# A change to a kernel

A Trainium2 kernel in Tile. Each change is traced through the code before it is run; then its result is given, and at the end why.

## The inputs

From the reference program:

~~~python
D_MODEL = 1024
BATCH = 1
SEQ = 512
DEPTH = 1
DEC_BATCH = 8
DEC_SEQ = 1
PAST_LEN = 1024
PAGE_SIZE = 128
N_HEADS = 8
HEAD_DIM = 64
KV_HEADS = 2
GQA_GROUP = N_HEADS // KV_HEADS
D_ATTN = N_HEADS * HEAD_DIM
D_CONV = D_MODEL - D_ATTN
D_KV = KV_HEADS * HEAD_DIM
CMP_BLOCK = 32
CMP_STRIDE = 16
CMP_RATIO = CMP_BLOCK // CMP_STRIDE
CMP_HIDDEN = HEAD_DIM
SLC_BLOCK = 64
SLC_TOPN = 16
N_LOCAL_BLOCKS = 2
WINDOW = 512
FORCED_SCORE = 1e4
CONV_WIDTH = 31
N_EXPERT_GROUPS = 4
EXPERTS_PER_GROUP = 8
N_EXPERTS = N_EXPERT_GROUPS * EXPERTS_PER_GROUP
D_EXPERT = 256
MOE_TOPK = 2
Q_BLOCK = 128
EPS = 1e-6
NEG_INF = -1e30
D_IN = D_ATTN + 6 * D_KV + 3 * N_HEADS + 2 * D_CONV
kernel_name = 'hymba_nsa_conformer_hmoe_step'
~~~

The reference program's inputs, by name, type and shape:

~~~text
x_prompt: float32 [1, 512, 1024]
x_sample: float32 [8, 1, 1024]
cache_cmp_kv: float32 [1, 80, 128, 2, 2, 64]
cache_slc_kv: float32 [1, 80, 128, 2, 2, 64]
state_win_kv: float32 [1, 8, 512, 2, 2, 64]
state_conv: float32 [1, 8, 30, 512]
page_table: int32 [8, 8]
c_prompt: float32 [1, 1024]
c_sample: float32 [8, 1024]
norm1_g: float32 [1, 1024]
w_ada: float32 [1, 1024, 6144]
b_ada: float32 [1, 6144]
w_in: float32 [1, 1024, 2328]
w_cmp1: float32 [1, 2, 32, 64, 64]
pos_cmp: float32 [1, 2, 32, 64]
w_cmp2: float32 [1, 2, 64, 64]
w_dw: float32 [1, 31, 512]
b_dw: float32 [1, 512]
conv_ln_g: float32 [1, 512]
conv_ln_b: float32 [1, 512]
g_attn_out: float32 [1, 512]
g_conv_out: float32 [1, 512]
w_out: float32 [1, 1024, 1024]
norm2_g: float32 [1, 1024]
w_group: float32 [1, 1024, 4]
b_group: float32 [1, 4]
w_router: float32 [1, 1024, 32]
b_router: float32 [1, 32]
w_gate: float32 [1, 32, 1024, 256]
w_up: float32 [1, 32, 1024, 256]
w_down: float32 [1, 32, 256, 1024]
final_g: float32 [1024]
~~~

## The kernel

This version passes the check below. Parts that the changes do not touch are left out, as marked.

~~~python
from contextlib import ExitStack
import ml_dtypes
import numpy as np
import concourse.bass as bass
import concourse.tile as tile
from concourse import mybir
F32 = mybir.dt.float32
BF16 = mybir.dt.bfloat16
F32R = mybir.dt.float32r
I32 = mybir.dt.int32
AF = mybir.ActivationFunctionType
ALU = mybir.AluOpType
AX = mybir.AxisListType
# ... lines 14 to 17 left out
SEQ, D, NB, DH, NE, DE = 512, 1024, 8, 64, 32, 256
NT = SEQ + NB
CAP = 64
NF = 6
# ... lines 22 to 34 left out
WOC, WOI, FI = 2, 3, (0, 0, 0, 0)
QUEUE = "wsC sq C wsA gw new r0 r1 r2 r3"
FILL = (3, 0, 4, 5, 7, 1, 2, 2, 0, 19, 12, 1, 1, 3, 2, 1, 0, 0, 9, 2, 2, 0, 3, 2, 2, 1, 1, 4, 2, 0, 6, 3, 0, 0, 0, 1, 5, 2, 1, 0, 3, 3, 2, 1, 2, 1, 10)
PRE = (7, 2, 5)
HV = 4
OV0 = NE + HV
MAXX = 16
NBLK = OV0 + MAXX
BIG = 8192.0
PW = 8 * 264
NPAGE = 21
CVS = 512
UP = 5
# ... lines 48 to 103 left out
def layout(x):
# ... lines 105 to 111 left out
    def quarters(rows, m=32):
# ... lines 113 to 120 left out
    wd = x["w_dw"][0].reshape(31, 4, 128).transpose(2, 0, 1).reshape(128, 124)
# ... lines 122 to 149 left out
    for nm, k in (("WG", "w_gate"), ("WU", "w_up")):
# ... lines 151 to 160 left out
def body(tc, I, O, dbg=lambda *a: None):
    nc = tc.nc
    es = ExitStack()
    def pool(name, bufs=1, **kw):
        return es.enter_context(tc.tile_pool(name=name, bufs=bufs, **kw))
    V, S, G, PE, SP = nc.vector, nc.scalar, nc.gpsimd, nc.tensor, nc.sync
    cp = pool("cp")
    pg = pool("pg", NPAGE)
    e2 = pool("e2", 2)
    ps = pool("ps", 2, space=PSUM)
    dr = pool("dr", space=DRAM)
    def page(name, w=2048):
        t = pg.tile([128, PW], F32, tag="E", name=name)
        return t[:, :w]
    def small(name, n=256):
        return e2.tile([128, 264], F32, tag="a1", bufs=6, name=name)[:, :n]
    def mid(name, n=512):
        return e2.tile([128, 512], F32, tag="b2", bufs=4, name=name)[:, :n]
    def acc(name, shape=(128, 512)):
        return ps.tile(list(shape), F32, tag="A", bufs=4, name=name)
    def tps(name, shape=(128, 512)):
        return ps.tile(list(shape), F32, tag="T", bufs=2, name=name)
    def lng(name, shape=(128, 512)):
        return ps.tile(list(shape), F32, tag="O", bufs=2, name=name)
    turn = [0]
    mark = {}
    def evac(out, in_, scale=None, eng=None):
        if eng is None:
            eng = "VS"[turn[0] % 2]
            turn[0] += 1
        if eng == "S":
            mark["S"] = S.activation(out, in_, AF.Copy, scale=1.0 if scale is None else scale)
        elif scale is None:
            mark["V"] = V.tensor_copy(out, in_)
        else:
            mark["V"] = V.tensor_scalar(out, in_, scale, None, op0=ALU.mult)
    def carve(t):
        at = [0]
# ... lines 199 to 207 left out
    CI = cp.tile([128, _EARLY], F32, name="CI")
# ... lines 209 to 219 left out
    def K(name):
        if name in _ROFF:
            a, n, half_ = _ROFF[name]
            return RC[:, a:a + n].bitcast(BF16) if half_ else RC[:, a:a + n]
        a, n = _OFF[name]
        return (CI if name == "pio" else CA)[:, a:a + n]
    ident, sel = CI[:, 0:128], CI[:, 128:256]
# ... lines 227 to 230 left out
    def load_raw(kind, pr, hs=(0, 1)):
        for h in hs:
            t = page(f"{kind}{pr}{h}")
            g = G.indirect_dma_start(out=t, out_offset=None, in_=I[kind],
                                     in_offset=bass.IndirectOffsetOnAxis(ap=cidx[:, pr, h:h + 1], axis=0))
# ... lines 236 to 240 left out
    def early(what, k):
# ... lines 242 to 250 left out
        elif what == "I":
            nm, src, n = INS[k]
# ... lines 253 to 264 left out
    INS = [("wkv0", lambda: I["WKV"][0], 264)] + [(f"wi{k}", lambda k=k: I["WI"][k], 256) for k in (1, 0, 3, 2)]
# ... lines 266 to 279 left out
    c4, g1q, bada = take(256), take(256), take(1536)
# ... lines 281 to 296 left out
    class Comp:
# ... lines 298 to 300 left out
        def flip(self, h, sp, R):
            n, b = self.n, self.base(h)
            if sp == 0:
                self.T[h] = (page("cTs") if n == 128 else mid("cTp")).rearrange("p (c s k n) -> p c s k n", c=2, s=4, k=2)
            for c in range(2):
                p = tps("cT", (128, 4, n))
                for j in range(4):
                    s8, k = 2 * sp + j // 2, j % 2
                    PE.transpose(p[:, j, :], R[b:b + n, c, k, 2 * s8:2 * s8 + 2, :], ident[b:b + n, b:b + n])
                evac(self.T[h][:, c, 2 * sp:2 * sp + 2].rearrange("p s k n -> p (s k) n"), p, eng=None if n == 128 else "S")
# ... lines 311 to 326 left out
    def reorder(pr, h):
        R = page("cR").rearrange("p (c k s d) -> p c k s d", c=2, k=2, s=8)
# ... lines 329 to 352 left out
        S.activation(th4, c4, AF.Tanh, scale=0.5)
        cs4 = small("cs4")
        V.scalar_tensor_tensor(cs4, th4, 1.0, c4, op0=ALU.add, op1=ALU.mult)
        V.transpose(cT.rearrange("p c q -> p (c q)"), cs4)
    hTp = [[page(f"h{nm}{j}", PW)[:, :4 * NT].rearrange("p (c t) -> p c t", c=4).bitcast(F32R) for j in range(2)] for nm in "TL"]
# ... lines 358 to 398 left out
    for j in range(len(units) + 2):
        if j < len(units):
            pr, h, sp = units[j]
            ahead_to(EN + 1 + int(EV * j))
            if sp == 0:
                R = reorder(pr, h)
            comps[pr].flip(h, sp, R)
        if j == 1:
            pb = tps("pb", (128, 1))
# ... lines 408 to 442 left out
        V.tensor_tensor(lo, full, hi, op=ALU.subtract)
    def input_tile(i):
        for hh in range(2):
            p = tps("xT")
# ... lines 447 to 450 left out
            for j in range(4):
                c = 4 * hh + j
                o, s_ = full[:, 128 * j:128 * j + 128], p[:, 128 * j:128 * j + 128]
# ... lines 454 to 458 left out
    def quarter_rstd(out, x, scale, eps):
        jk = small("jks")
        st = e2.tile([128, 2], F32, name="st", tag="st")
        S.activation(jk, x, AF.Square, accum_out=st[:, 0:1])
# ... lines 463 to 469 left out
    c4 = carve(cp.tile([128, 512], F32, name="c4", tag="c4"))
    wdwh = c4(124).rearrange("p (k b) -> p k b", b=4)
    with tc.issue_after(mark["V"].ins):
        V.tensor_scalar(wdwh, wdw, 0.5, None, op0=ALU.mult)
# ... lines 474 to 497 left out
    def conv(blk):
# ... lines 499 to 502 left out
        for k in range(29, -1, -1):
            s_ = 30 - k
# ... lines 505 to 519 left out
        V.tensor_tensor(sT_, sT_, wk.unsqueeze(2).to_broadcast([128, 4, 8, 30]), op=ALU.mult)
        V.tensor_reduce(ys, sT_, axis=AX.X, op=ALU.add)
# ... lines 522 to 535 left out
    def fold(sq, eng, out=None):
# ... lines 537 to 542 left out
        PE.matmul(p, sq, one, start=True, stop=True)
        rsq(ra[:, j, i:i + 1], p, 1.0 / 512, EPS if j == 0 else 4 * EPS, 1)
    on = c4(128)
# ... lines 546 to 666 left out
    V.tensor_scalar(gate, gate, 0.5, 0.5, op0=ALU.mult, op1=ALU.add)
# ... lines 668 to 687 left out
    for g in range(4):
# ... lines 689 to 697 left out
        if g == AG:
            plus_one_times(4, g2q)
            mrow = dr.tile([4, 1024], F32, name="mrow")
# ... lines 701 to 713 left out
    for pr in range(4):
# ... lines 715 to 730 left out
    def softmax(P, gcol):
        st = e2.tile([128, 4], F32, name="sst", tag="sst", bufs=4)
        V.tensor_reduce(st[:, 0:1], P, axis=AX.X, op=ALU.max, negate=True)
        S.activation(P, P, AF.Exp, bias=st[:, 0:1], accum_out=st[:, 1:2])
# ... lines 735 to 741 left out
        for pr in range(4):
# ... lines 743 to 745 left out
        V.tensor_scalar(Pc, Pc, rc_, None, op0=ALU.mult)
# ... lines 747 to 772 left out
        V.tensor_reduce(gs, ghm, axis=AX.X, op=ALU.add)
        V.tensor_scalar(gs, gs, 0.5, 0.5, op0=ALU.mult, op1=ALU.add)
    def scores_new():
        psn = acc("psn", (128, 64))
        for pr in range(4):
# ... lines 778 to 780 left out
    def mix_compressed():
        V.tensor_scalar(Pc, Pc, gs[:, 0:1], None, op0=ALU.mult)
        pcT = tps("pcT", (128, 128))
        PE.transpose(pcT, Pc, ident)
        PcT = mid("PcT", 128)
        evac(PcT, pcT)
        for pr in range(4):
# ... lines 788 to 793 left out
    def router_weights():
        t = small("A2t")
# ... lines 796 to 798 left out
        pbw = acc("pbw", (128, 36))
        for c in range(8):
            PE.matmul(pbw, B2T[:, 32 * c + 8:32 * c + 9].to_broadcast([128, 128]), wrg[:, c, :], start=(c == 0), stop=(c == 7))
        V.tensor_tensor(bw, pbw, b36, op=ALU.add)
    def compressed_prompt():
        V.memset(kcbd, 0.0)
        pk = acc("pkp", (128, 32))
# ... lines 806 to 809 left out
        pvv = acc("pvp", (32, 128))
        for k in range(2):
            PE.matmul(pvv[:, 64 * k:64 * k + 64], hidp[64:128, k, :], w2[64:128], start=True, stop=True)
        evac(Vcp, pvv, 0.5, "S")
    def keys_turned(br):
        p = tps("kTp")
        for i in range(4):
            PE.transpose(p[:, 128 * i:128 * i + 128], kv12[:, br, i, 0:128], ident)
        evac(KF[:, br], p)
# ... lines 819 to 821 left out
    def scores(kind, n, mask, noff):
        P = page("Ps", 2056) if kind == "SLC" else Pwin
        todo = []
        def close():
            sb, pr, kT, pS = todo.pop(0)
            PE.matmul(pS[32 * pr:32 * pr + 32, :], qb[:, pr, :], kT, start=True, stop=True)
            if pr == 3:
                V.tensor_tensor(P[:, 512 * sb:512 * sb + 512].rearrange("p (s c) -> p s c", s=4), pS.rearrange("p (s c) -> p s c", s=4),
                                mask.unsqueeze(1).to_broadcast([128, 4, 128]), op=ALU.add)
        for sb in range(n // 4):
            pS = acc("pS")
            for pr in range(4):
                pT = tps("pT")
                for j in range(4):
                    PE.transpose(pT[:, 128 * j:128 * j + 128], row(kind, pr, 4 * sb + j)[:, 0].rearrange("p k d -> p (k d)"), ident)
                kT = mid("kT")
                evac(kT, pT, None, kte.pop(0))
                todo.append((sb, pr, kT, pS))
# ... lines 840 to 845 left out
        V.tensor_tensor(P[:, w:w + 8], sn[:, noff:noff + 8], K("mnew"), op=ALU.add)
# ... lines 847 to 852 left out
    def mix(kind, P, n):
        for sb in range(n // 4):
            pT = tps("pT")
            for j in range(4):
                o = 512 * sb + 128 * j
                PE.transpose(pT[:, 128 * j:128 * j + 128], P[:, o:o + 128], ident)
            PT = mid("PT").rearrange("p (a b) -> p a b", a=4)
            evac(PT.rearrange("p a b -> p (a b)"), pT)
# ... lines 861 to 864 left out
    T = dict(spread=spread, im=block_scores, sel=selection, gn=gates_new, sn=scores_new, mc=mix_compressed, c0=lambda: chunks(0),
             c1=lambda: chunks(1), rw=router_weights, cp=compressed_prompt, k0=lambda: keys_turned(0), k1=lambda: keys_turned(1),
             n=normed, n0=lambda: normed_block(0), n1=lambda: normed_block(1), n2=lambda: normed_block(2), n3=lambda: normed_block(3),
             nq=normed_square, cs=conv_stats)
    plan = [p.split() for p in PLAN.split(",")]
    assert sorted(sum(plan, [])) == sorted(T)
    def steps():
        for nm in plan.pop(0) if plan else ():
            T[nm]()
# ... lines 874 to 879 left out
    Pwn = scores("WIN", 8, K("mown"), 32)
# ... lines 881 to 887 left out
    pnT = tps("pnT", (128, 128))
    PE.transpose(pnT, Pn, ident)
    PnT = mid("PnT", 128)
    evac(PnT, pnT)
    for pr in range(4):
        PE.matmul(po[32 * pr:32 * pr + 32, :], PnT[:, 32 * pr:32 * pr + 32], kvs[:, 128:256], start=False, stop=True)
    nw = O[8][0].rearrange("b (n s) c k d -> b n s (c k d)", s=8)
    for pr in range(4):
        t = raw["WIN", pr].rearrange("p s c k d -> p s (c k d)")
        SP.dma_start(nw[2 * pr:2 * pr + 2, :, 0:7].rearrange("b n s f -> (b n) s f"), t[:, 1:8])
        for b in range(2):
            SP.dma_start(nw[2 * pr + b, 0:63, 7], t[64 * b + 1:64 * b + 64, 0])
    osb = mid("osb", 128)
    evac(osb, po)
    poT = tps("poT", (128, 128))
    PE.transpose(poT, osb, ident)
    oTr, oTs = (c4(128).rearrange("p (g b) -> p g b", g=4) for _ in range(2))
# ... lines 905 to 910 left out
    V.tensor_tensor(oTs[:, :, 0:8], oTr[:, :, 0:8], gat.unsqueeze(2).to_broadcast([128, 4, 8]), op=ALU.mult)
    dbg("oTr", oTr)
    wo = {}
    def load_wo(*js):
        for j in js:
            t = page(f"wo{j}")
            SP.dma_start(t, I["WO"][j])
            wo[j] = t.rearrange("p (g n) -> p g n", g=4)
    ahead = {j: [] for j in range(NF)}
    def fetch(n):
        for j in range(NF):
            while n and len(ahead[j]) < 3:
                nm, b = ("WG", "WU", "WD")[len(ahead[j])], NE - NF + j
                t = page(f"{nm}{j}")
                SP.dma_start(t, I[nm][128 * b:128 * b + 128])
                ahead[j].append(t)
                n -= 1
    idb = cp.tile([128, 128], BF16, name="idb")
    cmb = cp.tile([128, 128], BF16, name="cmb")
    with tc.issue_after(mark["V"].ins):
        V.tensor_copy(idb, ident)
        V.tensor_copy(cmb, K("cm"))
    oTp = qT
    half = lambda t, j: t[:, 1024 * j:1024 * j + 1024]
    hrow = dr.tile([NT, 1024], F32, name="hrow")
    xrow = dr.tile([SEQ, 1024], F32, name="xrow")
    yrow = dr.tile([4 * NT, 512], F32, name="yrow")
# ... lines 938 to 940 left out
    with tc.issue_after(mark["V"].ins):
# ... lines 942 to 944 left out
    def out_new(j):
        pq = acc(("wsA", "wsC")[j], (128, 256))
# ... lines 947 to 954 left out
        evac(pqs[:, j], pq)
        yield
    def conv_out():
        for n in range(2):
            for i in range(4):
# ... lines 960 to 964 left out
                cx, xh = mid("cx"), x1[i][:, 512 * n:512 * n + 512]
# ... lines 966 to 969 left out
    QS = [page(f"QS{k}").bitcast(F32R).rearrange("p (g t) -> p g t", g=4) for k in range(2)]
    KS = page("KS").bitcast(F32R).rearrange("p (k r t) -> p k r t", k=2, r=2)
    KL = page("KL").bitcast(F32R)[:, 0:1024].rearrange("p (r t) -> p r t", r=2)
    V.tensor_copy(KT, KF[:, :, 0:128])
    ends = [(slice(64 * k, 64 * k + 64), slice(64 - 64 * k, 128 - 64 * k)) for k in range(2)]
    for br in range(2):
        for k, (r, r_) in enumerate(ends):
            S.activation(KS[r, k, br], KF[r, br], AF.Copy)
            S.activation(KS[r_, k, br], KF[r, br], AF.Copy)
        for k, (r, r_) in enumerate(ends):
            V.tensor_tensor(KL[r, br], KF[r, br], KS[r, k, br], op=ALU.subtract)
    def split_q(i):
        t = slice(128 * i, 128 * i + 128)
        for k, (r, r_) in enumerate(ends):
# ... lines 984 to 988 left out
    rt = page("rt", PW)
    take = carve(rt)
    def box(*d, half_=False):
        n = int(np.prod(d))
        t = take((n + 1) // 2).bitcast(BF16)[:, :n] if half_ else take(n)
        nm = "abcd"[:len(d)]
        return t.rearrange(f"p ({' '.join(nm)}) -> p {' '.join(nm)}", **dict(zip(nm, d))) if len(d) > 1 else t
    lg = box(5, 36)
    le, eq, eb = (e2.tile([128, 2, 32], F32, name=nm, bufs=1) for nm in ("le", "eq", "eb"))
    OH = box(5, 2, 32, half_=True)
    Cb = box(5, 32, half_=True)
    rk = box(3, 10)
    t8 = box(2, 8)
    sel3 = box(10, 3)
    kk = box(10)
    sm = box(8, 5)
    Rs = box(5, 2, 128, half_=True)
    BO = box(3, 10, NBLK, half_=True)
    BS = box(2, 10, NF, half_=True)
    msr = box(2, NF)
    gix = cp.tile([128, NBLK // 2], I32, name="gix")
    OH3 = BO.rearrange("p f a b -> p (f a b)")[:, :960].rearrange("p (a b c) -> p a b c", a=10, b=3)
    onb = cp.tile([128, 128], BF16, name="onb")
    plg, pps = {}, {}
    def route_start():
        G.memset(onb, 1.0)
        V.memset(lg[:, 4], 0.0)
    order = [4, 0, 1, 2, 3]
    def first(out, x, n, m, s_):
        V.tensor_reduce(m, x, axis=AX.X, op=ALU.max)
        t = eq[:, 0, :n]
        V.scalar_tensor_tensor(t, x, m, K("rev")[:, :n], op0=ALU.is_equal, op1=ALU.mult)
        V.tensor_reduce(s_, t, axis=AX.X, op=ALU.max)
        if out is not None:
            V.tensor_scalar(out, t, s_, None, op0=ALU.is_equal)
    def choose(i):
# ... lines 1025 to 1031 left out
        ng = eb[:, 0, 0:4]
        V.tensor_scalar(ng, eq[:, 0, :4], v(7), NEG, op0=ALU.not_equal, op1=ALU.mult)
        x, x2 = le[:, 0], le[:, 1]
        V.tensor_tensor(x.rearrange("p (g e) -> p g e", g=4), lg[:, i, 4:36].rearrange("p (g e) -> p g e", g=4),
                        ng.unsqueeze(2).to_broadcast([128, 4, 8]), op=ALU.add)
        first(OH[:, i, 0], x, 32, v(1), v(7))
        V.scalar_tensor_tensor(x2, OH[:, i, 0], 3 * NEG, x, op0=ALU.mult, op1=ALU.add)
        first(OH[:, i, 1], x2, 32, v(2), v(7))
        if i == 4:
            V.tensor_scalar(OH[:, 4], OH[:, 4], K("valid"), None, op0=ALU.mult)
        V.tensor_tensor(Cb[:, i], OH[:, i, 0], OH[:, i, 1], op=ALU.add)
        if i in (2, 3):
            static_part(i)
        pps[i] = tps("pps", (128, 32))
        before = order[:order.index(i)]
        for n, a in enumerate(before):
            PE.matmul(pps[i], onb, Cb[:, a, :], start=(n == 0), stop=False)
        PE.matmul(pps[i], K("trl"), Cb[:, i, :], start=(not before), stop=True)
    def place(i):
        m = eb
        V.tensor_tensor(m, OH[:, i], pps[i].unsqueeze(1).to_broadcast([128, 2, 32]), op=ALU.mult)
        r, k, r_ = rk[:, 0, 2 * i:2 * i + 2], kk[:, 2 * i:2 * i + 2], rk[:, 1, 2 * i:2 * i + 2]
        V.tensor_reduce(r, m, axis=AX.X, op=ALU.add)
        V.tensor_tensor(t8, r.unsqueeze(2).to_broadcast([128, 2, 8]), K("thr").unsqueeze(1).to_broadcast([128, 2, 8]), op=ALU.is_ge)
        V.tensor_reduce(k, t8, axis=AX.X, op=ALU.add)
        V.scalar_tensor_tensor(r_, k, -64.0, r, op0=ALU.mult, op1=ALU.add)
        for j in range(2):
            V.tensor_scalar(Rs[:, i, j], K("slot"), r_[:, j:j + 1], None, op0=ALU.is_equal)
        s3 = sel3[:, 2 * i:2 * i + 2]
        V.tensor_scalar(s3[:, :, 0], k, 0.0, None, op0=ALU.is_equal)
        V.tensor_scalar(s3[:, :, 1], k, 1.0, None, op0=ALU.is_equal)
        V.tensor_scalar(s3[:, :, 2], k, 2.0, -1.0, op0=ALU.is_ge, op1=ALU.mult)
        V.tensor_tensor(OH3[:, 2 * i:2 * i + 2], OH[:, i].unsqueeze(2).to_broadcast([128, 2, 3, 32]),
                        s3.unsqueeze(3).to_broadcast([128, 2, 3, 32]), op=ALU.mult)
        if i not in (2, 3):
            static_part(i)
        V.scalar_tensor_tensor(k, k, -1.0, s3[:, :, 2], op0=ALU.mult, op1=ALU.mult)
        if i == 4:
            V.tensor_scalar(k, k, K("inv"), None, op0=ALU.add)
    def static_rows():
        P_ = slice(NE - NF, NE)
        RsF = small("RsF").bitcast(BF16).rearrange("p (i j s) -> p i j s", i=2, j=2)
        r, m = rk[:, 2, 4:8].rearrange("p (i j) -> p i j", j=2), msr
        for i in (2, 3):
            V.tensor_tensor(m, OH[:, i, :, P_], pps[i][:, P_].unsqueeze(1).to_broadcast([128, 2, NF]), op=ALU.mult)
            V.tensor_reduce(r[:, i - 2], m, axis=AX.X, op=ALU.add)
            for j in range(2):
                V.tensor_scalar(RsF[:, i - 2, j], K("slot"), r[:, i - 2, j:j + 1], None, op0=ALU.is_equal)
        pf = acc("pf", (128, NF))
        for n, i in enumerate(order):
# ... lines 1082 to 1088 stand in the diff
        gather(0)
    def static_part(i):
        P_ = slice(NE - NF, NE)
        o = OH[:, i, :, P_] if i in (2, 3) else OH3[:, 2 * i:2 * i + 2, 0, P_]
        V.tensor_scalar(BS[:, 0, 2 * i:2 * i + 2], o, K("pio"), None, op0=ALU.mult)
        V.tensor_scalar(BS[:, 1, 2 * i:2 * i + 2], o, 128.0 * i - BIG, None, op0=ALU.mult)
    def gather(pr):
        G.indirect_dma_start(out=xg[pr % 2], out_offset=None, in_=hrow[:, :],
                             in_offset=bass.IndirectOffsetOnAxis(ap=gix[:, pr:pr + 1], axis=0), bounds_check=NT - 1, oob_is_err=False)
    def new_rows():
        V.tensor_scalar(pqs[:, 0], pqs[:, 0], ra[:, 0, 4:5], None, op0=ALU.mult)
        V.scalar_tensor_tensor(x1s, pqs[:, 1], ra[:, 1, 4:5], pqs[:, 0], op0=ALU.mult, op1=ALU.add)
        V.tensor_tensor(x1s, x1s, m4[:, 2], op=ALU.mult)
        V.tensor_tensor(x1s, x1s, xs4, op=ALU.add)
        dbg("x1s", x1s)
        quarter_rstd(rs2[:, 4:5], x1s, 1.0 / D, EPS)
        h2s = small("h2s")
# ... lines 1106 to 1110 left out
        h2sT = small("h2sT")
        V.transpose(h2sT, h2s)
        ql_ = plg[4] = tps("plg", (128, 36))
        for c in range(8):
            PE.matmul(ql_[:32, :], h2sT[:, 32 * c:32 * c + 32], wrg[:, c, :], start=(c == 0), stop=(c == 7))
        V.tensor_tensor(wA, wrg, A2T.unsqueeze(2).to_broadcast([128, 8, 36]), op=ALU.mult)
# ... lines 1117 to 1120 left out
        place(4)
        yield
    def project(i, n):
# ... lines 1124 to 1129 left out
        if i == 3:
            (V if n else G).tensor_tensor(h2b[1][:, 512 * n:512 * n + 512], xh, A2b[:, 512 * n:512 * n + 512], op=ALU.mult)
        SP.dma_start(xrow[128 * i:128 * i + 128, 512 * n:512 * n + 512], xh)
        S.activation(mid("sqx"), xh, AF.Square, scale=1.0 / 32, accum_out=ss2[:, 2 * i + n:2 * i + n + 1])
        yield
        p = tps("h2T")
        for j in range(4):
            PE.transpose(p[:, 128 * j:128 * j + 128], xh[:, 128 * j:128 * j + 128], ident)
        xT = mid("x1T")
        evac(xT, p, eng="S")
        yield
        plg[i] = tps("plg", (128, 36))
        for c in range(4):
            PE.matmul(plg[i], xT[:, 128 * c:128 * c + 128], wA[:, 4 * n + c, :], start=(c == 0), stop=(c == 3))
        if n == 0:
            S.activation(lg[:, i], plg[i], AF.Copy)
    def rows(i):
# ... lines 1147 to 1151 left out
        h2 = h2b[i % 2]
        if i < 3:
# ... lines 1154 to 1156 left out
            SP.dma_start(hrow[128 * i:128 * i + 128, :], h2)
        else:
            dg = small("dg", 128)
            V.tensor_scalar(dg, ident, rs2[:, i:i + 1], None, op0=ALU.mult)
            for n in range(2):
                c, p = slice(512 * n, 512 * n + 512), lng("h2p")
                PE.matmul(p, dg, h2[:, c], start=True, stop=False)
                PE.matmul(p, one[0:1, 0:1].to_broadcast([1, 128]), B2b[0:1, c], start=False, stop=True)
                evac(h2[:, c], p, eng="S")
                SP.dma_start(hrow[128 * i:128 * i + 128, c], h2[:, c])
        if i == 2:
            return
        if i == 3:
# ... lines 1170 to 1179 stand in the diff
        S.activation(sqs, oTr.unsqueeze(2).to_broadcast([128, 4, 4, 32]), AF.Square)
        f = fold(sqs.rearrange("p g r b -> p g (r b)"), G)
        yield
        row_stats(0, 4, f)
        yield
    def gate_wo():
        for n in range(2):
            G.tensor_tensor(wo[2 * n], wo[2 * n], m2b[:, 512 * n:512 * n + 512].unsqueeze(1).to_broadcast([128, 4, 512]), op=ALU.mult)
            yield
    ready = set()
    def queue():
        for nm in QUEUE.split():
            need, g = {"wsC": ("C", lambda: out_new(1)), "wsA": ("A", lambda: out_new(0)), "C": ("C", conv_out), "sq": ("C", stats_new),
                       "gw": ("A", gate_wo), "new": ("A", new_rows),
                       "r0": (0, lambda: rows(0)), "r1": (1, lambda: rows(1)), "r2": (2, lambda: rows(2)), "r3": (3, lambda: rows(3))}[nm]
            while need not in ready:
                yield False
            for _ in g():
                yield True
    fills, hooks = queue(), list(FILL)
    def fill(n=None):
        if n is None:
            n = hooks.pop(0)
# ... lines 1203 to 1209 stand in the diff
        if i == WOC:
            load_wo(1, 3)
            w1_, w2_ = page("mA"), page("mB")
            (m2b, A2b), (B2b, pqs) = [(half(t, 0), half(t, 1)) for t in (w1_, w2_)]
            h2b, xg = [m2b, pqs], [A2b, B2b]
            pqs = pqs[:, 0:512].rearrange("p (j f) -> p j f", j=2)
            SP.dma_start(m2b, mrow[0:1, :].to_broadcast([128, 1024]))
            x1p = [page("x1a"), page("x1b")]
            x1 = [half(x1p[i // 2], i % 2) for i in range(4)]
            for a in range(4):
                SP.dma_start(x1[a], I["X"][a])
            ready.add("C")
        if i == WOI:
            load_wo(0, 2)
            for v, r in ((A2b, 4), (B2b, 3)):
                SP.dma_start(v, mrow[r - 2:r - 1, :].to_broadcast([128, 1024]))
            ready.add("A")
        fetch(FI[i])
# ... lines 1228 to 1230 left out
        for br in (1, 2):
            P = [page("P").rearrange("p (g t) -> p g t", g=4) for _ in range(2)]
            st = [e2.tile([128, 3, 4], F32, name="ast", tag="ast", bufs=6) for _ in range(2)]
            for h0 in range(0, 4, nh):
                pS = [acc("pSp"), acc("pSp")]
# ... lines 1236 to 1247 left out
                for k in range(2):
                    V.tensor_reduce(st[k][:, 0, h0:h0 + nh], pS[k][:, :nh * L].rearrange("p (h l) -> p h l", h=nh),
                                    axis=AX.X, op=ALU.max, negate=True)
                for k in range(2):
                    for g in range(h0, h0 + nh):
                        o = (g - h0) * L
                        S.activation(P[k][:, g, :L], pS[k][:, o:o + L], AF.Exp, bias=st[k][:, 0, g:g + 1], accum_out=st[k][:, 1, g:g + 1])
            for k in range(2):
                V.reciprocal(st[k][:, 2], st[k][:, 1])
                V.tensor_tensor(st[k][:, 2], st[k][:, 2], gate[:, br, i, 4 * k:4 * k + 4], op=ALU.mult)
                for g in range(4):
                    if g == 3:
                        S.activation(P[k][:, g, :L], P[k][:, g, :L], AF.Copy, scale=st[k][:, 2, g:g + 1])
                    else:
                        V.tensor_scalar(P[k][:, g, :L], P[k][:, g, :L], st[k][:, 2, g:g + 1], None, op0=ALU.mult)
            for kt in range(i + 1):
                PT = []
                for k in range(2):
                    pT = tps("pTp")
                    for g in range(4):
                        PE.transpose(pT[:, 128 * g:128 * g + 128], P[k][:, g, 128 * kt:128 * kt + 128], ident)
                    PT.append(mid("PTp"))
                    evac(PT[k], pT, None, "VS"[k])
# ... lines 1271 to 1275 left out
        if later:
            later.pop()()
            ready.add(i - 1)
        pC = acc("pC", (128, 4, 2, 32))
        for g in range(4):
            PE.matmul(pC[:, g].rearrange("p k n -> p (k n)"), qT[:, g, 128 * i:128 * i + 128], kcbd, start=True, stop=True)
        Pc = small("Pcp").rearrange("p (k g n) -> p k g n", k=2, g=4)
        Pf = Pc.rearrange("p k g n -> p (k g) n")
        V.tensor_tensor(Pc, pC.rearrange("p g k n -> p k g n"),
                        K("cmask")[:, 32 * i:32 * i + 32].unsqueeze(1).unsqueeze(1).to_broadcast([128, 2, 4, 32]), op=ALU.add)
        st = e2.tile([128, 3, 8], F32, name="cst", tag="cst", bufs=2)
        V.tensor_reduce(st[:, 0], Pf, axis=AX.X, op=ALU.max)
        V.tensor_tensor(Pf, Pf, st[:, 0].unsqueeze(2).to_broadcast([128, 8, 32]), op=ALU.subtract)
        S.activation(Pf, Pf, AF.Exp)
        V.tensor_reduce(st[:, 1], Pf, axis=AX.X, op=ALU.add)
        V.reciprocal(st[:, 2], st[:, 1])
        V.tensor_tensor(st[:, 2], st[:, 2], gate[:, 0, i], op=ALU.mult)
        if i == 0:
            V.tensor_scalar(st[:, 2], st[:, 2], K("v31"), None, op0=ALU.mult)
        V.tensor_tensor(Pf, Pf, st[:, 2].unsqueeze(2).to_broadcast([128, 8, 32]), op=ALU.mult)
        for k in range(2):
            pT = tps("pTc", (32, 4, 128))
            for g in range(4):
                PE.transpose(pT[:, g, :], Pc[:, k, g, :], ident)
            PT = mid("PTc")
            evac(PT[:32].rearrange("p (g t) -> p g t", g=4), pT)
            PE.matmul(oT[64 * k:64 * k + 64, :], Vcp[0:32, 64 * k:64 * k + 64], PT[:32], start=False, stop=True)
        sq = mid("sqo").rearrange("p (g t) -> p g t", g=4)
        oTv = oT.rearrange("p (g t) -> p g t", g=4)
        S.activation(sq, oTv, AF.Square)
        V.tensor_tensor(oTp[:, :, 128 * i:128 * i + 128], oTv, gat.unsqueeze(2).to_broadcast([128, 4, 128]), op=ALU.mult)
        later.append(lambda i=i, f=fold(sq, G, small("sqf", 128)): row_stats(0, i, f))
    fetch(PRE[0])
    fill()
    later.pop()()
    ready.add(3)
    dbg("oTp", oTp[:, :, 0:512])
    fetch(PRE[1])
# ... lines 1314 to 1319 stand in the diff
        PE.matmul(pct, Cb[:, i, :], onb[:, 0:1], start=(n == 0), stop=(n == 4))
    for n, i in enumerate(order):
        PE.matmul(pcb, onb, Cb[:, i, :], start=(n == 0), stop=(n == 4))
    hl = cp.tile([32, 12], BF16, name="hl")
    V.scalar_tensor_tensor(hl[:, 0:1], pct, 64.0, K("dmask")[:32], op0=ALU.is_gt, op1=ALU.mult)
    V.tensor_tensor(hl[:, 1:2], K("dmask")[:32], hl[:, 0:1], op=ALU.subtract)
    V.tensor_scalar(hl[:, 4:12], K("thr")[:32], pct, None, op0=ALU.is_lt)
    with nc.allow_low_precision(reason="a whole number up to 8"):
        V.tensor_reduce(hl[:, 2:3], hl[:, 4:12], axis=AX.X, op=ALU.add)
    px = acc("px", (128, 3, 33))
    col = lambda k: hl[:, k:k + 1].to_broadcast([32, 128])
    PE.matmul(px[:, 0, :], col(0), K("su")[:32, :33], start=True, stop=True)
    PE.matmul(px[:, 1, :], col(1), K("su")[:32, :33], start=True, stop=False)
    PE.matmul(px[:, 1, :], col(0), K("al")[:32, :33], start=False, stop=True)
    PE.matmul(px[:, 2, :], col(2), K("su")[:32, :33], start=True, stop=True)
    T = cp.tile([128, 3, 32], BF16, name="T")
    hB = cp.tile([128, 32], F32, name="hB")
    q = cp.tile([128, 4, 33], F32, name="q")
    D_, P_ = slice(0, NE - NF), slice(NE - NF, NE)
    with tc.issue_after(mark["V"].ins):
        V.tensor_copy(T[:, 0, P_], K("eio")[:, :NF])
# ... lines 1341 to 1346 left out
    V.tensor_tensor(w, w, hB, op=ALU.mult)
    V.tensor_tensor(w, w, ql[:, :32], op=ALU.add)
    pos = cp.tile([128, 32], F32, name="pos")
    with tc.issue_after(mark["V"].ins):
        V.tensor_copy(pos[:, P_], K("eio")[:, :NF])
    V.tensor_scalar(pos[:, D_], w[:, D_], float(NF), None, op0=ALU.add)
    V.scalar_tensor_tensor(T[:, 0, D_], w[:, D_], float(HV), pos[:, D_], op0=ALU.min, op1=ALU.add)
    V.scalar_tensor_tensor(hB, rh[:, :32], float(HV), hB, op0=ALU.is_lt, op1=ALU.mult)
    ov = cp.tile([128, 33], F32, name="ov")
    V.scalar_tensor_tensor(ov, rh, float(HV), nx, op0=ALU.min, op1=ALU.subtract)
    V.scalar_tensor_tensor(w, T[:, 0], 1.0 - OV0, ov[:, :32], op0=ALU.add, op1=ALU.add)
# ... lines 1358 to 1363 stand in the diff
    V.tensor_tensor(bk, bk, kk, op=ALU.add)
    V.tensor_tensor(BO[:, 0], K("blk").unsqueeze(1).to_broadcast([128, 10, NBLK]), bk.unsqueeze(2).to_broadcast([128, 10, NBLK]), op=ALU.is_equal)
    S.activation(BO[:, 1], BO[:, 0], AF.Copy, scale=K("pio"))
    V.tensor_tensor(BO[:, 2], BO[:, 0], K("ti").unsqueeze(2).to_broadcast([128, 10, NBLK]), op=ALU.mult)
# ... lines 1368 to 1374 stand in the diff
    for s_ in range(2):
# ... lines 1376 to 1389 stand in the diff
    V.tensor_scalar(t6, pb[:, 1], 2.0, K("half"), op0=ALU.mult, op1=ALU.add)
    V.scalar_tensor_tensor(six, pb[:, 0], 4.0, t6, op0=ALU.mult, op1=ALU.add)
    fl = cp.tile([128, 2, NBLK], F32, name="fl")
    V.tensor_scalar(fl[:, 0], pb[:, 0], SEQ - BIG, None, op0=ALU.is_lt)
    V.tensor_scalar(fl[:, 1], pb[:, 0], SEQ - BIG, None, op0=ALU.is_ge)
    V.tensor_tensor(lg[:, :, 0:4], lg[:, :, 0:4], sm[:, 0].unsqueeze(2).to_broadcast([128, 5, 4]), op=ALU.subtract)
    S.activation(lg[:, :, 0:4], lg[:, :, 0:4], AF.Exp)
    V.tensor_reduce(sm[:, 3], lg[:, :, 0:4], axis=AX.X, op=ALU.add)
    V.tensor_tensor(sm[:, 4], sm[:, 2], sm[:, 1], op=ALU.subtract)
    S.activation(sm[:, 4], sm[:, 4], AF.Exp)
    V.scalar_tensor_tensor(sm[:, 5], sm[:, 4], 1.0, sm[:, 3], op0=ALU.add, op1=ALU.mult)
    w2 = rk[:, 0].rearrange("p (i j) -> p i j", j=2)
    V.reciprocal(w2[:, :, 0], sm[:, 5])
    V.tensor_tensor(w2[:, :, 1], w2[:, :, 0], sm[:, 4], op=ALU.mult)
    for f in range(3):
        h_ = box(10, half_=True)
        V.tensor_copy(h_, rk[:, 0])
        if f < 2:
            V.tensor_tensor(rk[:, 0], rk[:, 0], h_, op=ALU.subtract)
        F = BO[:, 1 + f] if f < 2 else small("F2", 5 * NBLK).bitcast(BF16).rearrange("p (a b) -> p a b", a=10)
        V.tensor_tensor(F, BO[:, 0], h_.unsqueeze(2).to_broadcast([128, 10, NBLK]), op=ALU.mult)
        for a in range(10):
            lastw = PE.matmul(pb[:, 2, :], Rs[:, a // 2, a % 2], F[:, a], start=(f == 0 and a == 0), stop=(f == 2 and a == 9))
    V.tensor_copy(wtb, pb[:, 2])
    xe = small("xe", MAXX * 16).bitcast(BF16).rearrange("p (a b) -> p a b", b=32)
    xr = small("xr", 2 * MAXX).rearrange("p (a b) -> p a b", a=2)
    xi = K("blk")[:, :MAXX]
    V.tensor_scalar(ov, ov, -1.0, None, op0=ALU.mult)
    V.tensor_tensor(xe, ov[:, 0:32].unsqueeze(1).to_broadcast([128, MAXX, 32]), xi.unsqueeze(2).to_broadcast([128, MAXX, 32]), op=ALU.is_le)
    V.tensor_reduce(xr[:, 0], xe, axis=AX.X, op=ALU.add)
    V.tensor_scalar(xr[:, 1], xi, ov[:, 32:33], 64.0, op0=ALU.is_ge, op1=ALU.mult)
    V.scalar_tensor_tensor(xr[:, 0], xr[:, 0], -1.0, xr[:, 1], op0=ALU.add, op1=ALU.add)
    xix = cp.tile([128, MAXX], I32, name="xix")
    V.tensor_scalar(xix, xr[:, 0], 128.0, K("pio"), op0=ALU.mult, op1=ALU.add)
    nxi = cp.tile([1, 1], I32, name="nxi")
    V.tensor_copy(nxi, ov[0:1, 32:33])
    rest.close()
# ... lines 1427 to 1522 stand in the diff
        for _ in range(2 if NF <= j < NF + HV else 1):
            todo.append((len(todo), lambda j=j, hold=hold: hold.setdefault(0, hold.get(0) or weights(j))))
    run(todo, asked)
    gfq = cp.tile([128, 256], F32, name="gfq", tag="c1")
    with tc.issue_after(mark["S"].ins):
        S.dma_start(gfq, I["GFQ"])
    gfb = page("gf")[:, 0:1024]
    SP.dma_start(gfb, I["GF"])
    xt = [page("xt0"), page("xt1")]
    for i in range(4):
        SP.dma_start(half(xt[i // 2], i % 2), xrow[128 * i:128 * i + 128])
# ... lines 1534 to 1539 stand in the diff
    ssf = cp.tile([128, 8], F32, name="ssf")
    rsf = cp.tile([128, 8], F32, name="rsf")
    ysq = mid("ysq").rearrange("p (a f) -> p a f", a=2)
    V.memset(ysq, 0.0)
    yt = [page(f"yt{i}") for i in range(4)]
    for i in range(4):
        for j in range(2):
            SP.dma_start(half(yt[i], j), ry[128 * i:128 * i + 128, 1024 * j:1024 * j + 1024])
        if i == 1:
            for q in range(4):
                SP.dma_start(ysq[32 * q:32 * q + 8].rearrange("p a (c j) -> p (a c) j", c=8),
                             ry[512:520].rearrange("b (x r j) -> b x r j", r=4, j=32)[:, :, q])
    fs = small("fs")
    def total(i):
        t, t1, x = half(yt[i], 0), half(yt[i], 1), half(xt[i // 2], i % 2)
        (G if i in GT else V).tensor_tensor(x, x, t, op=ALU.add)
# ... lines 1556 to 1567 left out
    def final(i):
        n = 1024 // TF[i]
        for h in range(TF[i]):
# ... lines 1571 to 1577 left out
            SP.dma_start(O[0][0, 128 * i:128 * i + 128, c], t)
    def sample():
        G.tensor_tensor(fs, ysq[:, 0], ysq[:, 1], op=ALU.add)
        G.tensor_tensor(fs, fs, m5s, op=ALU.mult)
        G.tensor_tensor(fs, fs, x1s, op=ALU.add)
    op = None
    for nm in ORD.split():
        with tc.issue_after(op.ins) if op is not None and nm[0] in ISS else ExitStack():
            r = (sample() if nm == "s" else quarter_rstd(rsf[:, 4:5], fs, 1.0 / D, EPS) if nm == "q" else
                 total(int(nm[1])) if nm[0] == "t" else final(int(nm[1])))
        if nm[0] == "t":
# ... lines 1589 to 1596 left out
def kernel(**inputs):
# ... lines 1598 to 1600 left out
    arrays, ins, outs = {}, {}, []
    for name, a in layout(inputs).items():
        arrays[f"in_{name}"] = a
        ins[name] = nc.dram_tensor(f"in_{name}", a.shape, mybir.dt.from_np(a.dtype), kind="ExternalInput").ap()
    for i, shape in enumerate(_OUTS):
        outs.append(nc.dram_tensor(f"out_{i}", shape, F32, kind="ExternalOutput").ap())
    with tile.TileContext(nc) as tc:
        body(tc, ins, outs)
    r = _run(nc, [arrays], core_ids=[0])
    return tuple(r.results[0][f"out_{i}"] for i in range(len(_OUTS)))
~~~

## The check

Each version is built for the chip and then run in the instruction-level simulator with its race detector on. The run must end, and the outputs must be finite and agree with the reference within bounds. A version can fail by a data race, a semaphore race, a deadlock, NaN or inf, wrong values, a read of memory that it has not written, or a refusal by the build. The simulator fills memory that was never written with NaN and refuses most reads of bytes that still belong to an earlier tile. Tile gives a tile its slot at its first write; tiles of one tag take their slots in the order in which the code first writes them, while other ready work may be reordered; a deadlock over slots is found when the kernel is built.

## Change 1, to the kernel above

~~~diff
--- before.py
+++ after.py
@@ -1082,7 +1082,7 @@
             for j in range(2):
                 a = 2 * i + j
                 for f in range(2):
-                    PE.matmul(pf, RsF[:, i - 2, j] if i in (2, 3) else Rs[:, i, j], BS[:, f, a], start=(n + j + f == 0), stop=(n == 4 and j + f == 2))
+                    chain[0] = PE.matmul(pf, RsF[:, i - 2, j] if i in (2, 3) else Rs[:, i, j], BS[:, f, a], start=(n + j + f == 0), stop=(n == 4 and j + f == 2))
         gf = pf.rearrange("p (a s) -> p a s", s=2)
         for s_ in range(2):
             V.tensor_scalar(gix[64 * s_:64 * s_ + 64, 0:NF // 2], gf[64 * s_:64 * s_ + 64, :, s_], BIG, None, op0=ALU.add)
@@ -1170,10 +1170,8 @@
             choose(2)
         choose(i)
         yield
-        if i == 3:
-            static_rows()
-            place(2)
-        place(i)
+        if i < 2:
+            place(i)
         yield
     def stats_new():
         sqs = mid("sqs").rearrange("p (g r b) -> p g r b", g=4, r=4)
@@ -1203,7 +1201,7 @@
         for _ in range(n):
             if not next(fills, False):
                 break
-    later = []
+    later, chain = [], [None]
     for i in range(4):
         if i < 3:
             split_q(i + 1)
@@ -1314,6 +1312,107 @@
     fill(1000)
     assert not hooks
     fetch(PRE[2])
+    xTs = h2b
+    m5h, mt = (cp.tile([128, 512], F32, name=nm, tag=tg) for nm, tg in (("m5h", "c3"), ("mt", "c4")))
+    for h in range(2):
+        SP.dma_start(m5h[64 * h:64 * h + 64], mrow[3:4, 512 * h:512 * h + 512].to_broadcast([64, 512]))
+    def at(W):
+        g, u, d = W
+        return g.rearrange("p (c f) -> p c f", c=8), u.rearrange("p (c f) -> p c f", c=8), d.rearrange("p (c n) -> p c n", c=2)
+    def weights(j):
+        if j < NF:
+            return at(ahead[j])
+        e = nc.values_load(exi[0:1, j - NF:j - NF + 1], engines=[mybir.EngineType.SP], min_val=0, max_val=NE - 1,
+                           skip_runtime_bounds_check_because="the positions are a permutation of the experts")
+        W = [page(f"eg{j}"), page(f"eu{j}"), page(f"ed{j}")]
+        for t, nm in zip(W, ("WG", "WU", "WD")):
+            SP.dma_start(t, I[nm][bass.ds(e * 128, 128)])
+        return at(W)
+    def left(x):
+        W = spare[x % len(spare)]
+        for t, nm in zip(W, ("WG", "WU", "WD")):
+            G.indirect_dma_start(out=t, out_offset=None, in_=I[nm],
+                                 in_offset=bass.IndirectOffsetOnAxis(ap=xix[:, x:x + 1], axis=0), bounds_check=NE * 128 - 1, oob_is_err=False)
+        return at(W)
+    def turned(pr, hh):
+        if hh == 0 and pr + 1 not in asked:
+            gather(pr + 1)
+        x = xg[pr % 2]
+        xT = xTs[pr % 2].rearrange("p (c t) -> p c t", c=8)
+        p = tps("xTp")
+        with in_turn():
+            for j in range(4):
+                c = 4 * hh + j
+                chain[0] = PE.transpose(p[:, 128 * j:128 * j + 128], x[:, 128 * c:128 * c + 128], ident)
+        evac(xT[:, 4 * hh:4 * hh + 4].rearrange("p a b -> p (a b)"), p, eng=None if pr else "S")
+    def up(b, W, cs):
+        s_ = b % 2
+        xT = xTs[b // 2 % 2].rearrange("p (c t) -> p c t", c=8)
+        if b not in pgus:
+            pgus[b] = acc("pgu", (128, 256))
+        with in_turn():
+            for c, (h, w) in ((c, hw) for c in cs for hw in enumerate(W[:2])):
+                chain[0] = PE.matmul(pgus[b][64 * h:64 * h + 64, :], xT[:, c, 64 * s_:64 * s_ + 64], w[:, c, :], start=(c == 0), stop=(c == 7))
+    def hidden(b):
+        pgu = pgus.pop(b)
+        hd = hds[b] = small("hd")
+        S.activation(hd[64:128], pgu[0:64], AF.Silu)
+        V.tensor_tensor(hd[64:128], pgu[64:128], hd[64:128], op=ALU.mult)
+    def flip(b):
+        hd = hds.pop(b)
+        pT = tps("hTp", (128, 2, 64))
+        with in_turn():
+            for c in range(2):
+                chain[0] = PE.transpose(pT[:, c, :], hd[64:128, 128 * c:128 * c + 128], ident[64:128, 64:128])
+        hTs_[b] = small("hTe", 128).rearrange("p (c t) -> p c t", c=2)
+        evac(hTs_[b], pT, eng="V")
+    def down(b, wd):
+        hT_ = hTs_.pop(b)
+        pd = acc("pd")
+        with in_turn():
+            for c, h in ((0, 0), (0, 1), (1, 0), (1, 1)):
+                chain[0] = PE.matmul(pd[64 * h:64 * h + 64, :], hT_[:, c, :], wd[:, c, 512 * h:512 * h + 512], start=(c == 0), stop=(c == 1))
+        ot = mid("ot")
+        V.tensor_scalar(mt, m5h, fl[:, 0, b:b + 1], fl[:, 1, b:b + 1], op0=ALU.mult, op1=ALU.add)
+        V.scalar_tensor_tensor(ot, pd, wtb[:, b:b + 1], mt, op0=ALU.mult, op1=ALU.mult)
+        st = G.indirect_dma_start(out=yrow[:, :], out_offset=bass.IndirectOffsetOnAxis(ap=six[:, b:b + 1], axis=0), in_=ot, in_offset=None,
+                                  bounds_check=4 * NT - 1, oob_is_err=False)
+        for o in scat:
+            tc.declare_no_dep(st.ins, o.ins, reason="rows of other slots")
+        scat.append(st)
+    def in_turn():
+        return tc.issue_after(chain[0].ins) if chain[0] is not None else ExitStack()
+    def run(blocks, asks):
+        before = None
+        for n, (b, W) in enumerate(blocks):
+            W = W()
+            if n == 0 and b:
+                turned(b // 2, 0)
+                turned(b // 2, 1)
+            if b:
+                up(b, W, range(0, UP))
+            if before:
+                flip(before[0])
+            if b:
+                up(b, W, range(UP, 8))
+            if b % 2 and n + 1 < len(blocks):
+                turned(b // 2 + 1, 0)
+            hidden(b)
+            if before:
+                down(*before)
+            if b % 2 and n + 1 < len(blocks):
+                turned(b // 2 + 1, 1)
+            before = b, W[2]
+        flip(before[0])
+        down(*before)
+    pgus, hds, hTs_, scat = {}, {}, {}, []
+    asked = {0, OV0 // 2, NBLK // 2}
+    fetch(3 * NF - sum(PRE) - sum(FI))
+    static_rows()
+    turned(0, 0)
+    turned(0, 1)
+    up(0, at(ahead[0]), range(8))
+    first_up = chain[0]
     pct = tps("pct", (32, 1))
     pcb = acc("pcb", (128, 32))
     for n, i in enumerate(order):
@@ -1358,6 +1457,16 @@
     V.tensor_tensor(w, w, hB, op=ALU.mult)
     V.scalar_tensor_tensor(T[:, 1], w, float(OV0), ov[:, :32], op0=ALU.add, op1=ALU.subtract)
     V.scalar_tensor_tensor(T[:, 2], ov[:, :32], 1.0 - OV0, hB, op0=ALU.add, op1=ALU.add)
+    pe = eb[0:32, 0]
+    V.tensor_tensor(pe, pos[0:32], ident[0:32, 0:32], op=ALU.mult)
+    V.tensor_reduce(t8[0:32, 0, 0:1], pe, axis=AX.X, op=ALU.add)
+    V.tensor_scalar(pe[:, :NE - NF], K("eio")[0:32, NF:32], t8[0:32, 0, 0:1], None, op0=ALU.is_equal)
+    pex = tps("pex", (1, NE - NF))
+    PE.matmul(pex, K("pio")[0:32], pe[:, :NE - NF], start=True, stop=True)
+    exi = cp.tile([1, NE - NF], I32, name="exi")
+    V.tensor_copy(exi, pex)
+    place(2)
+    place(3)
     V.tensor_tensor(OH3, OH3, T.unsqueeze(1).to_broadcast([128, 10, 3, 32]), op=ALU.mult)
     bk = box(10)
     V.tensor_reduce(bk, OH3.rearrange("p a f e -> p a (f e)"), axis=AX.X, op=ALU.add)
@@ -1368,7 +1477,8 @@
     pb = acc("ptb", (128, 3, NBLK))
     for f in (1, 2):
         for a in range(10):
-            PE.matmul(pb[:, 0, :], Rs[:, a // 2, a % 2], BO[:, f, a], start=(f == 1 and a == 0), stop=(f == 2 and a == 9))
+            with tc.issue_after(first_up.ins):
+                PE.matmul(pb[:, 0, :], Rs[:, a // 2, a % 2], BO[:, f, a], start=(f == 1 and a == 0), stop=(f == 2 and a == 9))
     six = cp.tile([128, NBLK], I32, name="six")
     wtb = cp.tile([128, NBLK], F32, name="wtb")
     ge = pb[:, 0].rearrange("p (a s) -> p a s", s=2)
@@ -1376,14 +1486,6 @@
         gi = V.tensor_scalar(gix[64 * s_:64 * s_ + 64, NF // 2:], ge[64 * s_:64 * s_ + 64, NF // 2:, s_], BIG, None, op0=ALU.add)
     rest = ExitStack()
     rest.enter_context(tc.issue_after(gi.ins))
-    pe = eb[0:32, 0]
-    V.tensor_tensor(pe, pos[0:32], ident[0:32, 0:32], op=ALU.mult)
-    V.tensor_reduce(t8[0:32, 0, 0:1], pe, axis=AX.X, op=ALU.add)
-    V.tensor_scalar(pe[:, :NE - NF], K("eio")[0:32, NF:32], t8[0:32, 0, 0:1], None, op0=ALU.is_equal)
-    pex = tps("pex", (1, NE - NF))
-    PE.matmul(pex, K("pio")[0:32], pe[:, :NE - NF], start=True, stop=True)
-    exi = cp.tile([1, NE - NF], I32, name="exi")
-    V.tensor_copy(exi, pex)
     for a in range(5):
         PE.matmul(pb[:, 1, :], Rs[:, a, 1], BO[:, 0, 2 * a + 1], start=(a == 0), stop=(a == 4))
     t6 = small("t6", NBLK)
@@ -1427,96 +1529,6 @@
     dbg("gix", gix)
     dbg("six", six)
     dbg("wtb", wtb)
-    xTs = h2b
-    m5h, mt = (cp.tile([128, 512], F32, name=nm, tag=tg) for nm, tg in (("m5h", "c3"), ("mt", "c4")))
-    for h in range(2):
-        SP.dma_start(m5h[64 * h:64 * h + 64], mrow[3:4, 512 * h:512 * h + 512].to_broadcast([64, 512]))
-    def at(W):
-        g, u, d = W
-        return g.rearrange("p (c f) -> p c f", c=8), u.rearrange("p (c f) -> p c f", c=8), d.rearrange("p (c n) -> p c n", c=2)
-    def weights(j):
-        if j < NF:
-            return at(ahead[j])
-        e = nc.values_load(exi[0:1, j - NF:j - NF + 1], engines=[mybir.EngineType.SP], min_val=0, max_val=NE - 1,
-                           skip_runtime_bounds_check_because="the positions are a permutation of the experts")
-        W = [page(f"eg{j}"), page(f"eu{j}"), page(f"ed{j}")]
-        for t, nm in zip(W, ("WG", "WU", "WD")):
-            SP.dma_start(t, I[nm][bass.ds(e * 128, 128)])
-        return at(W)
-    def left(x):
-        W = spare[x % len(spare)]
-        for t, nm in zip(W, ("WG", "WU", "WD")):
-            G.indirect_dma_start(out=t, out_offset=None, in_=I[nm],
-                                 in_offset=bass.IndirectOffsetOnAxis(ap=xix[:, x:x + 1], axis=0), bounds_check=NE * 128 - 1, oob_is_err=False)
-        return at(W)
-    def turned(pr, hh):
-        if hh == 0 and pr + 1 not in asked:
-            gather(pr + 1)
-        x = xg[pr % 2]
-        xT = xTs[pr % 2].rearrange("p (c t) -> p c t", c=8)
-        p = tps("xTp")
-        for j in range(4):
-            c = 4 * hh + j
-            PE.transpose(p[:, 128 * j:128 * j + 128], x[:, 128 * c:128 * c + 128], ident)
-        evac(xT[:, 4 * hh:4 * hh + 4].rearrange("p a b -> p (a b)"), p, eng=None if pr else "S")
-    def up(b, W, cs):
-        s_ = b % 2
-        xT = xTs[b // 2 % 2].rearrange("p (c t) -> p c t", c=8)
-        if b not in pgus:
-            pgus[b] = acc("pgu", (128, 256))
-        for c in cs:
-            for h, w in enumerate(W[:2]):
-                PE.matmul(pgus[b][64 * h:64 * h + 64, :], xT[:, c, 64 * s_:64 * s_ + 64], w[:, c, :], start=(c == 0), stop=(c == 7))
-    def hidden(b):
-        pgu = pgus.pop(b)
-        hd = hds[b] = small("hd")
-        S.activation(hd[64:128], pgu[0:64], AF.Silu)
-        V.tensor_tensor(hd[64:128], pgu[64:128], hd[64:128], op=ALU.mult)
-    def flip(b):
-        hd = hds.pop(b)
-        pT = tps("hTp", (128, 2, 64))
-        for c in range(2):
-            PE.transpose(pT[:, c, :], hd[64:128, 128 * c:128 * c + 128], ident[64:128, 64:128])
-        hTs_[b] = small("hTe", 128).rearrange("p (c t) -> p c t", c=2)
-        evac(hTs_[b], pT, eng="V")
-    def down(b, wd):
-        hT_ = hTs_.pop(b)
-        pd = acc("pd")
-        for c in range(2):
-            for h in range(2):
-                PE.matmul(pd[64 * h:64 * h + 64, :], hT_[:, c, :], wd[:, c, 512 * h:512 * h + 512], start=(c == 0), stop=(c == 1))
-        ot = mid("ot")
-        V.tensor_scalar(mt, m5h, fl[:, 0, b:b + 1], fl[:, 1, b:b + 1], op0=ALU.mult, op1=ALU.add)
-        V.scalar_tensor_tensor(ot, pd, wtb[:, b:b + 1], mt, op0=ALU.mult, op1=ALU.mult)
-        st = G.indirect_dma_start(out=yrow[:, :], out_offset=bass.IndirectOffsetOnAxis(ap=six[:, b:b + 1], axis=0), in_=ot, in_offset=None,
-                                  bounds_check=4 * NT - 1, oob_is_err=False)
-        for o in scat:
-            tc.declare_no_dep(st.ins, o.ins, reason="rows of other slots")
-        scat.append(st)
-    def run(blocks, asks):
-        before = None
-        for n, (b, W) in enumerate(blocks):
-            W = W()
-            if n == 0:
-                turned(b // 2, 0)
-                turned(b // 2, 1)
-            up(b, W, range(0, UP))
-            if before:
-                flip(before[0])
-            up(b, W, range(UP, 8))
-            if b % 2 and n + 1 < len(blocks):
-                turned(b // 2 + 1, 0)
-            hidden(b)
-            if before:
-                down(*before)
-            if b % 2 and n + 1 < len(blocks):
-                turned(b // 2 + 1, 1)
-            before = b, W[2]
-        flip(before[0])
-        down(*before)
-    pgus, hds, hTs_, scat = {}, {}, {}, []
-    asked = {0, OV0 // 2, NBLK // 2}
-    fetch(3 * NF - sum(PRE) - sum(FI))
     todo = []
     for j in range(NE):
         hold = {}
@@ -1534,6 +1546,7 @@
     spare = [[page(f"sg{j}"), page(f"su{j}"), page(f"sd{j}")] for j in range(3)]
     nxv = nc.values_load(nxi[0:1, 0:1])
     with tc.If(nxv > 0):
+        chain[0] = None
         gather(OV0 // 2)
         run([(b, lambda b=b: left(b - OV0)) for b in range(OV0, NBLK)], asked)
     ry = yrow.rearrange("(t a) f -> t (a f)", a=4)
~~~

### Trace

1. Hunks in order.
   - `static_rows`: the `pf` matmuls are also stored in `chain[0]`; operands unchanged.
   - `rows`: `static_rows(); place(2)` and `place(3)` leave `rows(3)`; only `i < 2` places there. Touches `pps` (tag "T"), `eb`, `rk`, `kk`, `Rs`, `OH3`.
   - `later, chain = [], [None]`.
   - The expert helpers move ahead of `pct`, with `in_turn()` edges. `m5h` (tag "c3") and `mt` (tag "c4") are declared there, and `m5h` is loaded there. The remaining `fetch`, `static_rows()`, `turned(0, 0)`, `turned(0, 1)` and `up(0, ...)` are issued there.
   - `run`: block 0 skips `turned` and `up`.
   - The `pe`/`pex`/`exi` block moves up, in front of new `place(2)` and `place(3)`.
   - The `pb[:, 0]` matmuls gain an edge to `first_up`.
   - The old `pe` block and the old helpers are removed. `chain[0] = None` is set inside the `If`.

2. `chain` as a name: `static_rows` is defined before `chain` is bound, but is now called only after `later, chain = [], [None]`. The closure cell is filled by then. `in_turn` is defined after `turned` and before any call. `first_up = chain[0]` is the last matmul of `up(0)`, so it is not None. The Python side holds.

3. Block 0 in `run`: `turned(0, 0)`, `turned(0, 1)` and `up(0, at(ahead[0]), range(8))` have already filled `pgus[0]`. With `b == 0`, `run` skips them and goes to `hidden(0)`. `W = W()` still gives `at(ahead[0])`, and `before = 0, W[2]` holds. In the `If`, b starts at OV0 = 36, so `n == 0 and b` is true and `turned(18, ...)` runs. No block is lost.

4. Does `ahead[0]` have three tiles at the early `up`? NF = 6 gives 18 tiles, PRE sums to 14 and FI to 0. The moved `fetch(18 - 14 - 0)` asks for the last 4. `ahead[0]` was filled by PRE[0] = 7. Closed.

5. Data for the early `turned(0, 0)`: `gather(0)` at the end of `static_rows` writes `xg[0]` from `hrow`. It uses `gix[:, 0:3]`, computed from `pf`. `BS` for i = 2, 3 comes from `static_part(i)` inside `choose`, and for 4, 0, 1 from `place`. `Rs` for 4, 0, 1 comes from their kept `place` calls. `RsF` is made in `static_rows` from `pps[2]` and `pps[3]`. So every operand of `pf` has a writer without `place(2)` or `place(3)`.

6. Consumers of the delayed `place`: `OH3` rows 4 to 7, `kk[4:8]` and `Rs[:, 2:4]`. First reads are `V.tensor_tensor(OH3, OH3, T...)`, `V.tensor_tensor(bk, bk, kk...)` and the `pb` matmuls, all after the new calls. In code order the values are written first. `rk[:, 2, 4:8]`, used by `static_rows`, is separate from `rk[:, 0:2]`, used by `place`. No wrong value follows.

7. PSUM slots, tag "T": `tps` allows `bufs=2`. Who holds them at the end of `fill(1000)`? `rows(3)` calls `choose(2)` and then `choose(3)`. Each does `pps[i] = tps("pps", (128, 32))`, written by the `onb` and `trl` matmuls. That is two tiles, `pps[2]` and `pps[3]`. The last readers printed are `static_rows` (`pps[i][:, P_]`) and `place(i)` (`V.tensor_tensor(m, OH[:, i], pps[i]...)`). No copy is taken in between, so each slot stays held until its own `place`.

8. What asks for tag "T" before `place(2)` in the new order? `static_rows` takes `pf` with `acc`, tag "A", so it does not. Then come:
   - `turned(0, 0)`: `p = tps("xTp")`
   - `turned(0, 1)`: a second `xTp`
   - `pct = tps("pct", (32, 1))`
   - `pex = tps("pex", (1, NE - NF))`
   - only then `place(2)` and `place(3)`

   The first `xTp` needs one of two slots, both held by `pps[2]` and `pps[3]`. Formerly `place(2)` and `place(3)` ran inside `rows(3)`, so both were free by this point.

9. Could the scheduler hoist `place(2)` over the stuck transpose, since it is Vector work and other ready work may be reordered? Its first instruction writes `m = eb`, the whole `[128, 2, 32]` tile, which is one buffer (`bufs=1`). Earlier in code, the moved block has `pe = eb[0:32, 0]`, written by `V.tensor_tensor(pe, pos[0:32], ident...)`. `pe` is rewritten by the `is_equal` line and read by `PE.matmul(pex, K("pio")[0:32], pe[:, :NE - NF], ...)`. The regions overlap, so the write of `m` must wait for that matmul.

10. The matmul into `pex` needs a tag "T" slot. Tiles of the tag are first written in code order, so it comes after both `xTp` tiles and `pct`. The first `xTp` waits for the release of `pps[2]`. That release waits for `place(2)`. The first instruction of `place(2)` waits for the read of `pe` by the `pex` matmul. The cycle closes: `xTp` slot → `place(2)` → `pe` read → `pex` slot → behind `xTp`.

11. Does `place(3)` offer an exit by freeing the other slot first? It writes the same `eb` and sits after both the `pe` block and `place(2)`. The two slots are blocked by the same link.

12. There is a second link independent of `pex`. `pe` reads `pos`, and `pos[:, D_]` comes from `w`, whose printed inputs include `hB` and `ql`. Some lines building these are left out. `hl` reads `pct` directly, and `px` reads `hl`. The `pct` tile also queues behind `xTp`. Step 10 does not need this path.

13. Remaining places, briefly. Tag "A" has four buffers. `pf` is released after `gix`. `pgus[0]` now stays live across `pcb`, `px` and `pb`, which fits four by the printed tiles; lines 1341 to 1346 are left out. `m5h` reuses tag "c3", whose earlier users are left out, so nothing is claimed there. The `pb` edge to `first_up` points backwards in code and forms no cycle alone, although `first_up` itself sits behind the stuck `xTp`. `xTs[0]` is `m2b` and `xg[0]` is `A2b`; both serve `rows` earlier, and their accesses are tracked.

14. Weighing: operands, indices and data order hold. The slot cycle of steps 7 to 11 rests on printed lines only: two `pps` tiles held, two buffers in the tag, and `eb` shared between `pe` and `place`. It does not depend on timing, since every legal reordering keeps the `eb` order and the tag order. It is met when the kernel is built, before any value is computed. The forecast is a deadlock over the "T" slots, reported by the build.

Verdict before the run: it deadlocks (chance of passing: 4 in 100).

### Result

The version deadlocked.

~~~text
DeadlockException: Deadlock detected!
Tile xTp_4527 (needed by I-4528, InstMatmult from kernel.py::1346) is waiting for a slot of tag 'T' of pool 'ps' (bufs=2); all of that tag's slots are held by pps_4437, pps_4461.
If the tiles on a line above must be live at the same time, raise bufs= for their tag or give some of them another tag.
  line 1620, in kernel: with tile.TileContext(nc) as tc:
~~~

## Trying a fix

Steps 7 to 10 found this fault. The message's `xTp_4527`, needed by `I-4528`, is the first early transpose of step 8. Its holders `pps_4437` and `pps_4461` are the `pps[2]` and `pps[3]` of step 7, which fill tag 'T' (bufs=2).

~~~diff
--- before.py
+++ after.py
@@ -1043,5 +1043,5 @@
         if i in (2, 3):
             static_part(i)
-        pps[i] = tps("pps", (128, 32))
+        pps[i] = (lng if i in (2, 3) else tps)("pps", (128, 32))
         before = order[:order.index(i)]
         for n, a in enumerate(before):
~~~

`pps[2]` and `pps[3]` move to tag "O", whose two buffers they fill after both `h2p` tiles of `rows(3)` are evacuated. The two "T" slots then serve `xTp`, `pct` and `pex`, and the late `place` calls stay. PSUM totals do not grow. Tag "A" holds `pgus[0]`, `pcb`, `px` and `pb`, four at most by printed lines. The main risk is a left-out line that takes an "O" or further "A" tile before `place(3)`; none is likely. Chance of passing: 82 in 100.

The patched version passed the check.

The pass confirms that with `pps[2]` and `pps[3]` in tag "O" the build orders the code and the outputs agree; the patched version was not run on a chip. The patch cures the fault and keeps every line of the change. It gives up both "O" buffers until `place(2)` and `place(3)`. The forecast's "none is likely" guessed at left-out lines. The `eb` link was not tested alone.

## Why change 1 failed

The deciding rule is Tile's slot rule: tiles of one tag are first written in code order, as the check states it, and a tile's slot stays taken until its last access. With `bufs=2` and both slots taken, the last reader of at least one holder must come before the next "T" tile or be free to move ahead of it. Before the change, `place(2)` and `place(3)` ran inside `rows(3)`, so both slots were free before `pct` and `pex`.

On a chip. The build stops while the instructions are being ordered, so no program exists and nothing reaches a chip.

The trace in hindsight. The forecast was right, and by the real cause; steps 7 to 10 decided it.

Step 5 is false in "It uses `gix[:, 0:3]`": `gather(0)` reads `gix[:, pr:pr + 1]`, that is `gix[:, 0:1]`; `static_rows` writes columns 0 to 2. The finding is unaffected.

The message settles the holders and the first waiter, not the `eb` link. Step 12 and the tag "A" count in step 13 leaned on left-out lines 1341 to 1346. The patched version keeps the moved helpers and passes, so the placement of `m5h` and the early `up(0)` did not fail the check. The trace named no second fault, and none showed.

To carry over. When a block that last reads a rotating PSUM tile is moved later, list every tile of that tag first written in between. If the tiles still held leave no slot for one of them, check whether a shared scratch tile, such as `eb` here, stops the reader from being scheduled earlier.
